# A change to a kernel

A Trainium2 kernel in Tile for eight cores. Each change is traced through the code before it is run; then its result is given, and at the end why.

## The inputs

From the reference program:

~~~python
D_MODEL = 1024
BATCH = 1
SEQ = 256
DEPTH = 2
HEAD_DIM = 64
ROPE_THETA = 10000.0
RMS_EPS = 1e-6
A_HEADS = 8
A_KV = 1
A_WINDOW = 128
A_QBLOCK = 128
B_HEADS = 8
B_KV = 2
CMP_LEN = 32
CMP_STRIDE = 16
CMP_HIDDEN = 256
SLC_LEN = 64
SLC_TOPN = 8
WIN_LEN = 512
B_QBLOCK = 128
FORCE_BONUS = 1e4
C_HEADS = 16
MOBA_BLOCK = 256
MOBA_TOPK = 3
C_QBLOCK = 32
A_QW = A_HEADS * HEAD_DIM
A_KVW = A_KV * HEAD_DIM
B_QW = B_HEADS * HEAD_DIM
B_KVW = B_KV * HEAD_DIM
B_GATEW = 3 * B_HEADS
C_W = C_HEADS * HEAD_DIM
EVEN_SIZES = (A_QW, A_KVW, A_KVW, A_QW, B_QW, B_KVW, B_KVW, B_KVW, B_KVW, B_KVW, B_KVW, B_GATEW, B_QW)
EVEN_WIDTH = A_QW + 2 * A_KVW + A_QW + B_QW + 6 * B_KVW + B_GATEW + B_QW
EVEN_OUT = A_QW + B_QW
ODD_SIZES = (C_W, C_W, C_W, C_W)
ODD_WIDTH = 4 * C_W
N_EVEN = (DEPTH + 1) // 2
N_ODD = DEPTH // 2
kernel_name = "hybrid_swa_nsa_moba_adaln_trunk"
_drawn_inputs = setup_float32
def setup_float32(seed: int = 0) -> dict:
    key = jax.random.key(0)
    ks = jax.random.split(key, 20)
    nrm = lambda k, shape, sc: jax.random.normal(k, shape, jnp.float32) * sc
    d = D_MODEL
    fl = CMP_LEN * HEAD_DIM
    return {
        "x": nrm(ks[0], (BATCH, SEQ, d), 1.0),
        "c": nrm(ks[1], (BATCH, d), 1.0),
        "w_ada": nrm(ks[2], (DEPTH, d, 3 * d), 0.5 * d ** -0.5),
        "b_ada": nrm(ks[3], (DEPTH, 3 * d), 0.01),
        "norm_g": 1.0 + nrm(ks[4], (DEPTH, d), 0.02),
        "w_in_even": nrm(ks[5], (N_EVEN, d, EVEN_WIDTH), d ** -0.5),
        "a_sinks": nrm(ks[6], (N_EVEN, A_HEADS), 0.5),
        "cmp_pe_k": nrm(ks[7], (N_EVEN, CMP_LEN, HEAD_DIM), 0.1),
        "cmp_w1_k": nrm(ks[8], (N_EVEN, fl, CMP_HIDDEN), fl ** -0.5),
        "cmp_w2_k": nrm(ks[9], (N_EVEN, CMP_HIDDEN, HEAD_DIM), CMP_HIDDEN ** -0.5),
        "cmp_pe_v": nrm(ks[10], (N_EVEN, CMP_LEN, HEAD_DIM), 0.1),
        "cmp_w1_v": nrm(ks[11], (N_EVEN, fl, CMP_HIDDEN), fl ** -0.5),
        "cmp_w2_v": nrm(ks[12], (N_EVEN, CMP_HIDDEN, HEAD_DIM), CMP_HIDDEN ** -0.5),
        "w_out_even": nrm(ks[13], (N_EVEN, EVEN_OUT, d), EVEN_OUT ** -0.5),
        "w_in_odd": nrm(ks[14], (N_ODD, d, ODD_WIDTH), d ** -0.5),
        "w_out_odd": nrm(ks[15], (N_ODD, C_W, d), C_W ** -0.5),
        "final_g": 1.0 + nrm(ks[16], (d,), 0.02),
    }
def setup_float32(seed=0):
    import zlib
    import numpy as np
    out = dict(_drawn_inputs(seed))
    spreads = {}
    factors = {'b_ada': 8.0,
     'norm_g': 8.0,
     'a_sinks': 8.0,
     'cmp_pe_k': 8.0,
     'cmp_w1_k': 4.694,
     'cmp_w2_k': 4.795,
     'cmp_pe_v': 8.0,
     'final_g': 2.865}
    for name, (base, spread) in spreads.items():
        noise = np.random.default_rng([zlib.crc32(name.encode()), seed]).standard_normal(out[name].shape)
        drawn = base * np.exp(spread * noise) if base else spread * noise
        out[name] = __import__('jax').numpy.asarray(drawn.astype(out[name].dtype))
    for name, factor in factors.items():
        out[name] = (out[name] * factor).astype(out[name].dtype)
    return out
def setup_inputs():
    return {k: jnp.asarray(v).astype(jnp.bfloat16) for k, v in setup_float32(0).items()}
~~~

## The kernel

This version passes the check below. Parts that the changes do not touch are left out, as marked.

~~~python
import numpy as np
import ml_dtypes
from concourse import mybir
import concourse.bass as bass
DT = mybir.dt
F32, F16, BF = DT.float32, DT.float16, DT.bfloat16
ALU = mybir.AluOpType
ACTF = mybir.ActivationFunctionType
AX = mybir.AxisListType
GROUPS = [list(range(8))]
NEG = -1e30
EPS = 1e-6
RB, RC, RSC = -3.3344550716194297, 4.9975207018395285, 7.091915587226941
NULL = -1e20
def _run(chains):
    heap = [(t, n, g) for n, (t, g) in enumerate(chains)]
    while heap:
        heap.sort(key=lambda e: (e[0], e[1]))
        t, n, g = heap.pop(0)
        try:
            heap.append((t + next(g), n, g))
        except StopIteration:
            pass
def input_shard_spec():
    cores = ("core_a", "core_b", "hbm")
# ... lines 26 to 55 left out
def kernel(tc, ins, outs):
# ... lines 57 to 65 left out
    with tc.sbuf_pool(name="sb", bufs=1) as sb, \
         tc.sbuf_pool(name="wk", bufs=2) as wk, \
         tc.psum_pool(name="pp", bufs=4) as pp, \
         tc.psum_pool(name="pt", bufs=2) as pt, \
         tc.psum_pool(name="pq", bufs=1) as pq, \
         tc.psum_pool(name="pw", bufs=1) as pw:
        def S(shape, dt, name):
            return sb.tile(shape, dt, name=name)
        def bank(pool, dt, name):
            n = 512 if dt == F32 else 1024
            tag = {id(pp): "pp", id(pt): "pt", id(pq): "pq"}[id(pool)]
            return pool.tile([128, n], dt, name=name, tag=tag)
        V, A, P, T = nc.vector, nc.scalar, nc.gpsimd, nc.tensor
        warm = pw.tile([128, 512], F32, name="warm")
# ... lines 80 to 86 left out
        def heat(n):
            for _ in range(n):
                T.matmul(warm[:], wsrc[:, 0:128], wsrc[:], start=True, stop=True)
        SYNC = mybir.DependencyInfo(mybir.DependencyClass.Sync, mybir.DependencyReason.SCHED_ONLY)
        gate = {}
        def gated(key, eng, fn):
            gate.setdefault(key, []).append((eng, fn))
        def release(key, after=None):
            trig = after
            for eng, fn in gate.pop(key, []):
                o, i_ = fn()
                d = eng.dma_start(out=o, in_=i_)
                tc.add_manual_dep(d.ins, (trig or cc.last_trigger).ins.name, SYNC, reason="loads behind the exchange")
# ... lines 100 to 104 left out
        def adasrc(l, h):
            return (wada[l][:, 4 * h:4 * h + 4, :],
                    ins["w_ada"][l, :, :].rearrange("(p k) c -> p k c", k=8)[:, 4 * h:4 * h + 4, :])
# ... lines 108 to 115 left out
        for i in range(2):
            sy.dma_start(out=x_sb[:, i, :], in_=ins["x"][0, 128 * i:128 * i + 128, :])
        A.activation(tanh0[:], wsrc[:, bass.ds(pida, 1)], ACTF.Tanh)
        w0 = S([128, 8, 387], BF, "w0")
        we = ins["w_in_even"]
# ... lines 121 to 124 left out
        def w0src(pos, n, off):
            return (w0[:, :, pos:pos + n], we[0, :, bass.ds(off, n)].rearrange("(k p) c -> p k c", p=128))
# ... lines 127 to 147 left out
        for h in range(2):
            gated("EK", sy, lambda h=h: adasrc(1, h))
        w1 = S([128, 8, 4, 128], BF, "w1")
        def w1src(j, a=0, b=8):
            return (w1[:, a:b, j, :],
                    ins["w_in_odd"][0, 128 * a:128 * b, bass.ds(pid * 128 + 1024 * j, 128)].rearrange("(k p) c -> p k c", p=128))
        for i, n in enumerate("kv"):
# ... lines 155 to 171 left out
        def rtab(t, i, u, a=0, b=64):
            return rope[:, t, i, a:b].unsqueeze(1).broadcast_to([128, u, b - a])
# ... lines 174 to 180 left out
        def rsqrt(y, parts, n):
            m = wk.tile([128, 1], F32, name="rq_m" + n)
            d = wk.tile([128, 8], F32, name="rq_d" + n)
            u = wk.tile([128, 1], F32, name="rq_u" + n)
            w = wk.tile([128, 1], F32, name="rq_w" + n)
            V.tensor_scalar(d[:], parts, RSC / 1024, RSC * EPS / 8, ALU.mult, ALU.add, accum_out=m[:])
            yield 200
            V.tensor_scalar(u[:].bitcast(DT.int32), m[:].bitcast(DT.int32), -0.5, 0x5F3759DF, ALU.mult, ALU.add)
            yield 200
            V.scalar_tensor_tensor(w[:], u[:], m[:], u[:], ALU.mult, ALU.mult)
            yield 200
            V.scalar_tensor_tensor(w[:], w[:], RB, w[:], ALU.add, ALU.mult)
            yield 200
            V.scalar_tensor_tensor(y, w[:], RC, u[:], ALU.add, ALU.mult)
            yield 200
            return m[:]
# ... lines 197 to 206 left out
        e2s = [S([128, 128], F16, f"e2s{i}") for i in range(2)]
        e2 = [S([128, 8, 128], F16, f"e2{i}") for i in range(2)]
        ess = [S([128, 1], F32, f"ess{i}") for i in range(2)]
        es = [S([128, 8, 1], F32, f"es{i}") for i in range(2)]
# ... lines 211 to 221 left out
        P.memset(g4[:], 1.0)
        va1 = S([128, 2, 2, 65], F16, "va1")
        P.memset(va1[:, :, :, 64:65], 1.0)
        E = mybir.EngineType
        bufs = [e0, f0, ec] + ek + e1 + e2 + es + e3 + e4 + et
        with tc.collective(replica_groups=GROUPS, sems=len(bufs), shared_outs=[b[:] for b in bufs]) as cc, \
             tc.manual_schedule(engines={E.PE, E.DVE, E.Activation, E.Pool}):
            sems = list(cc.sems)
            def gather(dst, src, pat="R p f -> S p R f"):
                s = sems.pop(0)
                n = cc.remote_dma_broadcast_einops(dst[:], src[:], remote_sem=s, repeat=pat)
                cc.wait_inc(s, n, acquire=[dst[:]])
            ct = S([128, 8], F32, "ct")
            A.activation(ct[:], c_sb[:], ACTF.Tanh, scale=0.5)
            V.tensor_scalar(ct[:], ct[:], 0.5, 0.5, ALU.mult, ALU.add)
            cf = S([128, 8], F32, "cf")
# ... lines 238 to 243 left out
            adap = {}
            def adamm(l, ks=range(8)):
                if ks[0] == 0:
                    adap[l] = bank(pp if l else pq, F32, f"ada{l}")
                ps = adap[l]
                for k in ks:
                    for j in range(3):
                        last["ada"] = T.matmul(ps[:, 2 * j:2 * j + 2], wada[l][:, k, 128 * j:128 * j + 128], ch[:, k, :],
                                 start=k == 0 and j == 0, stop=k == 7, skip_group_check=True)
            def adaout(l, dst):
                pv = adap[l][:, 0:6].rearrange("p (j t) -> p j t", t=2)
                tm = S([128, 3], F32, f"adat{l}")
                last["tm"] = V.tensor_tensor(tm[:], pv[:, :, 0], rc[:, 16 + 3 * l:19 + 3 * l], ALU.add)
                yield
                V.tensor_tensor(dst[:], pv[:, :, 1], tm[:], ALU.add)
            xt = S([128, 8, 256], BF, "xt")
            def xtr(i):
                for h in range(2):
                    ps = bank(pp if i else pt, BF, f"xt{i}{h}")
                    for k in range(4):
                        T.transpose(ps[:, 128 * k:128 * k + 128], x_sb[:, i, 512 * h + 128 * k:512 * h + 128 * k + 128], idb[:])
                    last["xt"] = (V.tensor_copy if h else A.copy)(xt[:, 4 * h:4 * h + 4, 128 * i:128 * i + 128],
                                                                  ps[:, 0:512].rearrange("p (k r) -> p k r", k=4))
            heat(8)
            rps = bank(pp, BF, "rps")
            T.transpose(rps[:, 0:22], rw[0:22, :], idb[0:22, 0:22])
            V.tensor_copy(rc[:], rps[:, 0:22])
            adamm(0)
            for _ in adaout(0, e0s):
                pass
            gather(e0, e0s)
            release("E0", last["tm"])
            xtr(0)
            xtr(1)
            gps0 = bank(pp, F32, "gram")
            for i in range(2):
                r = slice(128 * i, 128 * i + 128)
                for k in range(8):
                    T.matmul(gps0[:, r], xt[:, k, r], xt[:, k, r], start=k == 0 and i == 0, stop=k == 7, skip_group_check=True)
            ssx = S([128, 2], F32, "ssx")
            rs0 = S([128, 2], F32, "rs0")
# ... lines 285 to 314 left out
            def modulate(k):
                V.tensor_scalar(hh[:, k, :], xt[:, k, :], G0[:, 1, k:k + 1], None, ALU.mult)
                if k in (0, 2, 3, 5, 6):
                    A.activation(hl[:, k, :], xt[:, k, :], ACTF.Copy, scale=G0[:, 2, k:k + 1])
                elif k in (4, 7):
                    P.tensor_scalar(hl[:, k, :], xt[:, k, :], G0[:, 2, k:k + 1], None, ALU.mult)
                else:
                    V.tensor_scalar(hl[:, k, :], xt[:, k, :], G0[:, 2, k:k + 1], None, ALU.mult)
# ... lines 323 to 327 left out
            for _ in rq0:
                pass
            swb = S([128, 387], F32, "swb")
            swp = bank(pq, F32, "swp")
            for k in range(8):
                T.matmul(swp[:, 0:128], sh0[:, k:k + 1].broadcast_to([128, 128]), w0[:, k, 0:128], start=k == 0, stop=k == 7)
            pk = bank(pp, F32, "pk")
            pqq = bank(pp, F32, "pqq")
            def proj(p, lo, hi, ks=range(8), each=None):
                n = hi - lo
                for k in ks:
                    for i in range(2):
                        for h in (hh, hl):
                            T.matmul(p[:, n * i:n * i + n], h[:, k, 128 * i:128 * i + 128], w0[:, k, lo:hi],
                                     start=k == 0 and i == 0 and h is hh, stop=k == 7 and h is hl, skip_group_check=True)
            proj(pk, 0, 128)
            A.copy(swb[:, 0:128], swp[:, 0:128])
            proj(pqq, 128, 256, range(6))
            hz = S([128, 8, 256], F16, "hz")
            for k in range(8):
                if k in (1, 4, 7):
                    P.tensor_scalar(hz[:, k, :], xt[:, k, :], G0[:, 0, k:k + 1], None, ALU.mult)
                else:
                    A.activation(hz[:, k, :], xt[:, k, :], ACTF.Copy, scale=G0[:, 0, k:k + 1])
            swq = bank(pp, F32, "swq")
            for k in range(8):
                T.matmul(swq[:, 0:128], sh0[:, k:k + 1].broadcast_to([128, 128]), w0[:, k, 128:256], start=k == 0, stop=k == 7)
# ... lines 355 to 361 left out
            def kchain(i):
# ... lines 363 to 377 left out
                yield 350
                tk = bank(pq if i else pt, F16, f"tk{i}")
                T.transpose(tk[:, 0:128], skk[:, i, :], idh[:])
                ekc[i] = V.tensor_copy(eks[i][:, 0:128], tk[:, 0:128])
                yield 1
            rps2 = bank(pt, BF, "rps2")
            T.transpose(rps2[:, 0:54], rw[:], idb[0:54, 0:54])
            peT = S([128, 32], BF, "peT")
# ... lines 386 to 396 left out
            release("EK", ekc[0])
            swz = bank(pp, F32, "swz")
            for k in range(8):
                T.matmul(swz[:, 0:131], sh0[:, k:k + 1].broadcast_to([128, 128]), w0[:, k, 256:387], start=k == 0, stop=k == 7)
            A.copy(swb[:, 256:387], swz[:, 0:131])
            pz = bank(pp, F32, "pz")
            for k in range(8):
                for i in range(2):
                    T.matmul(pz[:, 131 * i:131 * i + 131], hz[:, k, 128 * i:128 * i + 128], w0[:, k, 256:387],
                             start=k == 0 and i == 0, stop=k == 7, skip_group_check=True)
            hp = bank(pq, F32, "hp")
            for n in range(2):
                for m in range(16):
                    T.matmul(hp[64 * n:64 * n + 64, 0:15], w1c[:, n, m, :],
                             peT[:, 16 * n + m:16 * n + m + 1].broadcast_to([128, 15]),
                             start=m == 0, stop=False, skip_group_check=True)
            own = S([128, 5], F32, "own")
            gate0, gate1, G1 = own[:, 0:1], own[:, 1:2], own[:, 4:5]
            sh1 = S([128, 8], F16, "sh1")
            st = S([128, 2, 2, 192], F16, "st")
            TQ = S([128, 2, 4, 128], F16, "TQ")
            prq = S([128, 2, 2, 64], F32, "prq")
            tqs = []
            def tqcopy(i):
                A.activation(TQ[:, i].rearrange("p u d -> p (u d)"), tqs[i][:, 0:512], ACTF.Copy, scale=0.125)
            for i in range(2):
                V.scalar_tensor_tensor(prq[:, i].rearrange("p u d -> p (u d)"), pqq[:, 128 * i:128 * i + 128],
# ... lines 424 to 427 left out
            dg0 = S([128, 128], F32, "dg0")
            A.activation(dg0[:], idf, ACTF.Copy, scale=gate0)
            gr0 = S([128, 128], F32, "gr0")
            wo0g = S([128, 8, 128], F16, "wo0g")
            def qrope(i):
                q1 = wk.tile([128, 2, 64], F32, name="q1")
                q2 = wk.tile([128, 2, 64], F32, name="q2")
                qr = wk.tile([128, 2, 64], F32, name="qr")
                P.tensor_tensor(q1[:], prq[:, i], rtab(0, i, 2), ALU.mult)
                V.tensor_tensor(q2[:, :, 0:32], prq[:, i, :, 32:64], rtab(1, i, 2, 0, 32), ALU.mult)
                V.tensor_tensor(q2[:, :, 32:64], prq[:, i, :, 0:32], rtab(1, i, 2, 32, 64), ALU.mult)
                V.tensor_tensor(qr[:], q1[:], q2[:], ALU.add)
                qrs.append(qr)
            def qhilo(i):
                V.tensor_copy(st[:, i, :, 0:64], qrs[i][:])
                yield 1
                V.tensor_copy(st[:, i, :, 128:192], qrs[i][:])
                V.tensor_tensor(st[:, i, :, 64:128], qrs[i][:], st[:, i, :, 0:64], ALU.subtract)
                yield 1
            def qtr(i):
                ps = bank(pt, F16, f"tq0{i}")
                for n, (u, o) in enumerate([(0, 0), (0, 64), (1, 0), (1, 64)]):
                    T.transpose(ps[:, 128 * n:128 * n + 128], st[:, i, u, o:o + 128], idh[:])
                tqs.append(ps)
# ... lines 452 to 459 left out
            def zevac():
                for i in range(2):
                    A.activation(prz[:, i, :], pz[:, 131 * i:131 * i + 131], ACTF.Copy, scale=rs0[:, i:i + 1])
            def zadd():
                P.tensor_tensor(prz[:], prz[:], swb[:, 256:387].unsqueeze(1).broadcast_to([128, 2, 131]), ALU.add)
            def ztanh():
                A.activation(ez[:], prz[:], ACTF.Tanh, scale=0.5)
            def zgate_a():
                P.tensor_scalar(ez[:], ez[:], 0.5, 0.5, ALU.mult, ALU.add)
                P.tensor_copy(g4[:, :, 0:3], ez[:, :, 128:131])
            def zgate_b():
                P.tensor_tensor(sz[:].rearrange("p i b d -> p i (b d)"), prz[:, :, 0:128], ez[:, :, 0:128], ALU.mult)
            shb = S([128, 512], F16, "shb")
            wog = S([128, 8, 128], F16, "wog")
            cTs = [S([128, 128], F16, f"cT{n}") for n in range(2)]
# ... lines 475 to 484 left out
            zadd()
            vps = bank(pt, F16, "vps")
            q0 = qhilo(0)
            for _ in q0:
                pass
            heat(2)
            qtr(0)
# ... lines 492 to 500 left out
            def hidden(n):
                for m in range(16):
                    T.matmul(hp[64 * n:64 * n + 64, 0:15], w1c[:, n, m, :], cTs[n][:, m:m + 113:8],
                             start=False, stop=m == 15, skip_group_check=True)
            hidden(0)
            hidden(1)
            g0p = bank(pt, F32, "g0p")
            T.matmul(g0p[:, 0:128], onesf[:], dg0[:], start=True, stop=True)
            st0 = [{}, {}]
            x1 = S([128, 2, 128], F32, "x1")
            rs1 = S([128, 2], F32, "rs1")
            qkT = [S([128, 256], F16, f"qkT{i}") for i in range(2)]
            F = {}
            def outmm(i):
                yp = yp0s[i]
                for r in range(8):
                    T.matmul(yp[:, 0:128], wo0g[:, r, :], e1[i][:, r, :], start=False, stop=r == 7, skip_group_check=True)
                return yp
            def resid0(i):
                yp0s[i] = yp = bank(pp, F32, f"yp{i}")
                T.matmul(yp[:, 0:128], idb[:], xt[:, bass.ds(pidt, 1), 128 * i:128 * i + 128].rearrange("p o f -> p (o f)"),
                         start=True, stop=False, skip_group_check=True)
            yp0s = {}
            def scoreS(i):
                nk = 128 * (i + 1)
                st0[i]["S"] = sS = bank(pp, F32, f"sS{i}")
                st0[i]["sv3"] = sv3 = sS[:, 0:2 * nk].rearrange("p (b k) -> p b k", b=2)
                for kb in (range(i, -1, -1)):
                    o = sv3[:, :, 128 * kb:128 * kb + 128]
                    if kb == i:
                        T.matmul(o, idb[:], mdiag2, start=True, stop=False, skip_group_check=True)
                    for t in range(2):
                        T.matmul(o, TQ[:, i, 2 + t, :], ek[kb][:, bass.ds(sq4 + 2, 2), 0:128],
                                 start=False, stop=t == 1, skip_group_check=True)
                st0[i]["nm"] = wk.tile([128, 3], F32, name="nm")
                st0[i]["pr"] = wk.tile([128, 3, 256], F16, name="pr")
                st0[i]["esk"] = wk.tile([128, 1], F32, name="esk")
            def scoreA(i):
                st0[i]["A"] = sA = bank(pp, F32, f"sA{i}")
                first = True
                for kb in range(i + 1):
                    o = slice(128 * kb, 128 * kb + 128)
                    T.matmul(sA[:, o], idb[:], mdiag if kb == i else mprev, start=first, stop=False, skip_group_check=True)
                    first = False
                    for t in range(2):
                        T.matmul(sA[:, o], TQ[:, i, t, :], ek[kb][:, 0, 0:128], start=False, stop=t == 1, skip_group_check=True)
            def redS(i):
                V.tensor_reduce(st0[i]["nm"][:, 0:2], st0[i]["sv3"], AX.X, ALU.max, negate=True)
            def redA(i):
                nm = st0[i]["nm"]
                V.tensor_reduce(nm[:, 2:3], st0[i]["A"][:, 0:128 * (i + 1)], AX.X, ALU.max, negate=True)
                V.tensor_scalar(nm[:, 2:3], nm[:, 2:3], snkf[:, 1:2], None, ALU.min)
            def expS(i):
                for b in range(2):
                    A.activation(st0[i]["pr"][:, b, 0:128 * (i + 1)], st0[i]["sv3"][:, b, :], ACTF.Exp, bias=st0[i]["nm"][:, b:b + 1])
            def expA(i):
                nm = st0[i]["nm"]
                A.activation(st0[i]["pr"][:, 2, 0:128 * (i + 1)], st0[i]["A"][:, 0:128 * (i + 1)], ACTF.Exp, bias=nm[:, 2:3])
                A.activation(st0[i]["esk"][:], nm[:, 2:3], ACTF.Exp, bias=snkf[:, 0:1])
            def ptr(i, bs, pool=pt):
                if "pT" not in st0[i]:
                    st0[i]["pT"] = wk.tile([128, 6, 128], F16, name="pT")
                tp = bank(pool, F16, f"tp{i}{bs[0]}")
                for b in bs:
                    st0[i]["tp", b] = (tp, bs[0])
                    for kb in range(i + 1):
                        n = (b - bs[0]) * (i + 1) + kb
                        T.transpose(tp[:, 128 * n:128 * n + 128], st0[i]["pr"][:, b, 128 * kb:128 * kb + 128], idh[:])
            def pcopy(i, e, lo, hi):
                nk = 128 * (i + 1)
                tp, b0 = st0[i]["tp", lo]
                e(st0[i]["pT"][:, lo * (i + 1):hi * (i + 1), :].rearrange("p k q -> p (k q)"), tp[:, nk * (lo - b0):nk * (hi - b0)])
            def pvmm(i):
                st0[i]["pv"] = pv = bank(pp, F32, f"pv{i}")
                for b in range(3):
                    for kb in range(i + 1):
                        v = ek[kb][:, 0, 128:193] if b == 2 else \
                            ek[kb][:, bass.ds(sq4 + 2 + b, 1), 128:193].rearrange("p o f -> p (o f)")
                        T.matmul(pv[:, 65 * b:65 * b + 65], st0[i]["pT"][:, b * (i + 1) + kb, :], v,
                                 start=b == 0 and kb == 0, stop=kb == i, skip_group_check=True)
            def norm_a(i):
                for _ in norm_a1(i):
                    pass
            def norm_a1(i):
                pvv = st0[i]["pv"][:, 0:195].rearrange("p (b d) -> p b d", b=3)
                st0[i]["den"] = den = wk.tile([128, 3], F32, name="den")
                V.tensor_copy(den[:, 0:2], pvv[:, 0:2, 64])
                V.tensor_tensor(den[:, 2:3], pvv[:, 2, 64:65], st0[i]["esk"][:], ALU.add)
                yield
                V.reciprocal(den[:], den[:])
                yield
                V.tensor_tensor(den[:], den[:], g4[:, i, 1:4], ALU.mult)
            def norm_b(i):
                for _ in norm_b1(i):
                    pass
            def norm_b1(i):
                pvv = st0[i]["pv"][:, 0:195].rearrange("p (b d) -> p b d", b=3)
                den = st0[i]["den"]
                st0[i]["ob"] = ob = wk.tile([128, 128], F16, name="ob")
                st0[i]["o3"] = o3 = wk.tile([128, 3, 64], F32, name="o3")
                V.tensor_tensor(o3[:, 0:3:2, :], pvv[:, 0:3:2, 0:64], den[:, 0:3:2].unsqueeze(2).broadcast_to([128, 2, 64]), ALU.mult)
                yield
                V.scalar_tensor_tensor(o3[:, 1, :], pvv[:, 1, 0:64], den[:, 1:2], o3[:, 0, :], ALU.mult, ALU.add)
                V.tensor_tensor(ob[:, 64:128], o3[:, 2, :], sz[:, i, 1], ALU.mult)
            def fin1(i):
                o3 = st0[i]["o3"]
                V.scalar_tensor_tensor(o3[:, 1, :], pcv[:, i, 0:64], dc[:, i:i + 1], o3[:, 1, :], ALU.mult, ALU.add)
                yield
                ob = st0[i]["ob"]
                V.tensor_tensor(ob[:, 0:64], o3[:, 1, :], sz[:, i, 0], ALU.mult)
                op = bank(pt, F16, f"op{i}")
                T.transpose(op[:, 0:128], ob[:], idh[:])
                yield
                A.copy(e1s[i][:], op[:, 0:128])
                gather(e1[i], e1s[i])
            qrope(1)
            A.activation(hu[:], hp[:, 0:15], ACTF.Square)
            for _ in qhilo(1):
                pass
            V.scalar_tensor_tensor(hu[:], hu[:], 1.0 / 0.044715, hp[:, 0:15], ALU.add, ALU.mult)
            A.activation(hu[:], hu[:], ACTF.Tanh, scale=0.7978845608028654 * 0.044715)
            ztanh()
            zgate_a()
            zgate_b()
            A.copy(gr0[:], g0p[:, 0:128])
            scoreS(0)
            qtr(1)
            scoreA(0)
            tqcopy(1)
            V.scalar_tensor_tensor(hx[:], hu[:], 1.0, hp[:, 0:15], ALU.add, ALU.mult)
            V.tensor_scalar(hg[:, 0, :], hx[:], 0.5, None, ALU.mult)
            V.scalar_tensor_tensor(hg[:, 1, :], hx[:], 0.5, hg[:, 0, :], ALU.mult, ALU.subtract)
            kp = bank(pq, F32, "kp")
            for t in range(2):
                T.matmul(kp[0:64, 0:15], w2c[0:64, :], hg[0:64, t, :], start=t == 0, stop=t == 1, skip_group_check=True)
            T.matmul(kp[0:15, 64:128], hg[64:128, 0, :], w2c[64:128, :], start=True, stop=True, skip_group_check=True)
            adamm(1, range(4))
            V.tensor_copy(ecs[0:64, 0:15], kp[0:64, 0:15])
            V.tensor_copy(ecs[0:15, 16:80], kp[0:15, 64:128])
            ecl = V.tensor_tensor(ecs[64:128, 0:15], kp[0:64, 0:15], ecs[0:64, 0:15], ALU.subtract)
            gather(ec, ecs)
            release("EC", ecl)
            redS(0)
            scoreS(1)
            scoreA(1)
            redA(0)
            redS(1)
            redA(1)
            expS(0)
            expA(0)
            ptr(0, (0, 1, 2))
            pcopy(0, V.tensor_copy, 0, 3)
            expS(1)
            for r in range(8):
                P.tensor_tensor(wo0g[:, r, :], wo0[:, r, :], gr0[:], ALU.mult)
            sC = bank(pq, F32, "sC")
            T.matmul(sC[:, 0:32], idb[:], mcmp, start=True, stop=False, skip_group_check=True)
            for i in range(2):
                for t in range(2):
                    for r in range(4):
                        T.matmul(sC[:, 16 * i:16 * i + 16], TQ[:, i, 2 + t, :],
                                 ec[:, bass.ds(sq4 + r, 1), 0:16].rearrange("p o f -> p (o f)"),
                                 start=False, stop=t == 1 and r == 3, skip_group_check=True)
            heat(1)
            pvmm(0)
            V.tensor_reduce(nmc[:], sC[:, 0:32].rearrange("p (i c) -> p i c", i=2), AX.X, ALU.max, negate=True)
            for i in range(2):
                A.activation(pc[:, 16 * i:16 * i + 16], sC[:, 16 * i:16 * i + 16], ACTF.Exp, bias=nmc[:, i:i + 1])
            expA(1)
            na0 = norm_a1(0)
            next(na0)
            next(na0)
            tpc = bank(pt, F16, "tpc")
            for i in range(2):
                T.transpose(tpc[0:16, 128 * i:128 * i + 128], pc[:, 16 * i:16 * i + 16], idh[:])
            ptr(1, (0, 1))
            ptr(1, (2,), pp)
            pcopy(1, A.copy, 0, 2)
            pcopy(1, A.copy, 2, 3)
            V.tensor_copy(pcT[:], tpc[0:16, 0:256])
            next(na0, None)
            norm_b(0)
            pvc = bank(pq, F32, "pvc")
            for i in range(2):
                for r in range(4):
                    T.matmul(pvc[:, 65 * i:65 * i + 65], pcT[:, 128 * i:128 * i + 128],
                             ec[0:16, bass.ds(sq4 + r, 1), 16:81].rearrange("p o f -> p (o f)"),
                             start=i == 0 and r == 0, stop=r == 3, skip_group_check=True)
            pcv = pvc[:, 0:130].rearrange("p (i d) -> p i d", i=2)
            adamm(1, range(4, 8))
            pvmm(1)
            shc = S([128, 4], F16, "shc")
            def shmm():
                sp = bank(pt, F32, "shcp")
                for j in range(4):
                    for k in range(8):
                        T.matmul(sp[:, j:j + 1], w1[:, k, j, :], sh1[:, k:k + 1],
                                 start=k == 0 and j == 0, stop=k == 7, skip_group_check=True)
                return sp
            def shrow():
                sp = bank(pp, F32, "shp")
                for j in range(4):
                    T.matmul(sp[:, 128 * j:128 * j + 128], shc[:, j:j + 1].broadcast_to([128, 128]), idh[:],
                             start=j == 0, stop=True, skip_group_check=True)
                return sp
            heat(3)
            na = norm_a1(1)
            V.reciprocal(dc[:], pcv[:, :, 64])
            V.tensor_tensor(dc[:], dc[:], g4[:, :, 0], ALU.mult)
            ao = adaout(1, f0s)
            next(ao)
            f0v = fin1(0)
            next(f0v)
            next(ao, None)
            gather(f0, f0s)
            next(na)
            next(f0v)
            next(na)
            resid0(0)
            resid0(1)
            heat(2)
            next(f0v, None)
            next(na, None)
            f0f = f0[:].rearrange("p r j -> p (r j)")
            nb = norm_b1(1)
            next(nb)
            V.tensor_copy(sh1[:], f0f[:, 0:8])
            for _ in nb:
                pass
            f1v = fin1(1)
            next(f1v)
            scp = shmm()
            next(f1v)
            next(f1v, None)
            A.copy(shc[:], scp[:, 0:4])
            yps = [outmm(0)]
            for t in range(2):
                P.tensor_scalar(rq[:, t, :, 0, :], rope[:, t], 0.125, None, ALU.mult)
                P.tensor_copy(rq[:, t, :, 1, :], rope[:, t])
            V.tensor_copy(own[:, 2:3], f0f[:, bass.ds(pidv + 8, 1)])
            V.scalar_tensor_tensor(G1, own[:, 2:3], 1.0, own[:, 3:4], ALU.add, ALU.mult)
            V.tensor_copy(own[:, 1:2], f0f[:, bass.ds(pidv + 16, 1)])
            dg = S([128, 128], F32, "dg")
            V.tensor_scalar(dg[:], idf, gate1, None, ALU.mult)
            gr = S([128, 128], F32, "gr")
            def outp0(i):
                yp = yps[i]
                e2op = V.tensor_scalar(e2s[i][:], yp[:, 0:128], G1, None, ALU.mult)
                gather(e2[i], e2s[i])
                sqb = wk.tile([128, 128], BF, name="sqb")
                A.activation(sqb[:], yp[:, 0:128], ACTF.Square)
                A.copy(x1[:, i, :], yp[:, 0:128])
                sqs.append(sqb)
                return e2op
            def sumsq(i):
                sqb = sqs[i]
                ssp = bank(pq, F32, f"ssp{i}")
                T.matmul(ssp[:, 0:1], sqb[:], onesb[:], start=True, stop=True)
                op = A.copy(ess[i][:], ssp[:, 0:1])
                gather(es[i], ess[i])
                return op
            sqs = []
            outp0(0)
            shp = shrow()
            gps = bank(pt, F32, "gps")
            T.matmul(gps[:, 0:128], onesf[:], dg[:], start=True, stop=True)
            heat(2)
            sumsq(0)
            A.copy(gr[:], gps[:, 0:128])
            yps.append(outmm(1))
            outp0(1)
            pjs = [bank(pp, F32, f"pj{i}") for i in range(2)]
            ms = {}
            L = [{}, {}]
            qes = [S([128, 4, 64], F16, f"qe{i}") for i in range(2)]
            t1s = [S([128, 4, 64], F16, f"u1{i}") for i in range(2)]
            t2s = [S([128, 4, 64], F16, f"u2{i}") for i in range(2)]
            qks = [S([128, 256], F16, f"qk{i}") for i in range(2)]
            def rs(i):
                ms[i] = yield from rsqrt(rs1[:, i:i + 1], es[i][:].rearrange("p r o -> p (r o)"), "y")
            def inproj(i, ks):
                for k in ks:
                    T.matmul(pjs[i][:], e2[i][:, k, :], w1[:, k].rearrange("p j c -> p (j c)"), start=k == 0, stop=False, skip_group_check=True)
            def evac(i):
                V.scalar_tensor_tensor(qes[i][:].rearrange("p u d -> p (u d)"), pjs[i][:, 0:256], rs1[:, i:i + 1],
                                       shb[:, 0:256], ALU.mult, ALU.add)
            def shift(i):
                L[i]["sd"] = sd = wk.tile([128, 1], F32, name="sd")
                V.scalar_tensor_tensor(sd[:], ms[i], 1.0 / RSC, rs1[:, i:i + 1], ALU.mult, ALU.mult)
                dgs = wk.tile([128, 128], F16, name="dgs")
                A.activation(dgs[:], idh[:], ACTF.Copy, scale=sd[:])
                L[i]["dgs"] = dgs
            def shiftmm(i):
                dgs = L[i]["dgs"]
                T.matmul(pjs[i][:, 256:512], dgs[:], shb[:, 256:512], start=False, stop=True, skip_group_check=True)
            def rope1(i):
                qe, t1, t2 = qes[i], t1s[i], t2s[i]
                V.tensor_tensor(t1[:].rearrange("p (t u) d -> p t u d", t=2), qe[:].rearrange("p (t u) d -> p t u d", t=2),
                                rq[:, 0, i].unsqueeze(2).broadcast_to([128, 2, 2, 64]), ALU.mult)
                yield 200
                for a in (0, 32):
                    V.tensor_tensor(t2[:, :, a:a + 32].rearrange("p (t u) d -> p t u d", t=2),
                                    qe[:, :, 32 - a:64 - a].rearrange("p (t u) d -> p t u d", t=2),
                                    rq[:, 1, i, :, a:a + 32].unsqueeze(2).broadcast_to([128, 2, 2, 32]), ALU.mult)
                    yield 200
            def ropesum(i):
                V.tensor_tensor(qks[i][:].rearrange("p (u d) -> p u d", u=4), t1s[i][:], t2s[i][:], ALU.add)
            def qktr(i):
                qps = bank(pt, F16, f"qt{i}")
                for h in (1, 0):
                    T.transpose(qps[:, 128 * h:128 * h + 128], qks[i][:, 128 * h:128 * h + 128], idh[:])
                V.tensor_copy(qkT[i][:], qps[:, 0:256])
            def wogpart(rr):
                for r in rr:
                    P.tensor_tensor(wog[:, r, :], wo1[:, r, :], gr[:], ALU.mult)
            def vz(i):
                pj, sc = pjs[i], rs1[:, i:i + 1]
                L[i]["p1"] = p1 = wk.tile([128, 128], F32, name="p1")
                A.activation(va1[:, i, :, 0:64], pj[:, 256:384].rearrange("p (h d) -> p h d", h=2), ACTF.Copy, scale=sc)
                A.activation(p1[:], pj[:, 384:512], ACTF.Copy, scale=sc)
            def silu1(i):
                p1 = L[i]["p1"]
                ez = wk.tile([128, 128], F32, name="ez1")
                L[i]["sz"] = sz1 = wk.tile([128, 128], F32, name="sz1")
                A.activation(ez[:], p1[:], ACTF.Tanh, scale=0.5)
                P.tensor_scalar(ez[:], ez[:], 0.5, 0.5, ALU.mult, ALU.add)
                P.tensor_tensor(sz1[:], p1[:], ez[:], ALU.mult)
            def score1(i, pools):
                nk = 128 * (i + 1)
                ss = L[i]["s"] = []
                for h in range(2):
                    s = bank(pools[h], F32, f"s1{i}{h}")
                    T.matmul(s[:, nk - 128:nk], idb[:], mdiag, start=True, stop=False, skip_group_check=True)
                    ss.append(s)
                for h in range(2):
                    p = slice(64 * h, 64 * h + 64)
                    s = ss[h]
                    for kb in range(i + 1):
                        T.matmul(s[:, 128 * kb:128 * kb + 128], qkT[i][p, 0:128], qkT[kb][p, 128:256],
                                 start=False, stop=True, skip_group_check=True)
            def red1(i):
                L[i]["nm"] = nm = wk.tile([128, 2], F32, name="nm1")
                for h in range(2):
                    V.tensor_reduce(nm[:, h:h + 1], L[i]["s"][h][:, 0:128 * (i + 1)], AX.X, ALU.max, negate=True)
            def exp1(i):
                nk = 128 * (i + 1)
                L[i]["pr"] = pr = wk.tile([128, 2, 256], F16, name="pr1")
                for h in range(2):
                    A.activation(pr[:, h, 0:nk], L[i]["s"][h][:, 0:nk], ACTF.Exp, bias=L[i]["nm"][:, h:h + 1])
            def ptr1(i, h, e):
                nk = 128 * (i + 1)
                if h == 0:
                    L[i]["pT"] = wk.tile([128, 4, 128], F16, name="pT1")
                tp = bank(pt, F16, f"tq{i}{h}")
                for kb in range(i + 1):
                    T.transpose(tp[:, 128 * kb:128 * kb + 128], L[i]["pr"][:, h, 128 * kb:128 * kb + 128], idh[:])
                e(L[i]["pT"][:, h * (i + 1):(h + 1) * (i + 1), :].rearrange("p k q -> p (k q)"), tp[:, 0:nk])
            def pv1(i):
                L[i]["pv"] = pv = bank(pp, F32, f"pw{i}")
                for h in range(2):
                    for kb in range(i + 1):
                        T.matmul(pv[:, 65 * h:65 * h + 65], L[i]["pT"][:, h * (i + 1) + kb, :], va1[:, kb, h, :],
                                 start=h == 0 and kb == 0, stop=kb == i, skip_group_check=True)
            def o1(i):
                pvv = L[i]["pv"][:, 0:130].rearrange("p (b d) -> p b d", b=2)
                den = wk.tile([128, 2], F32, name="den1")
                V.reciprocal(den[:], pvv[:, :, 64])
                L[i]["o2"] = o2 = wk.tile([128, 128], F16, name="o2")
                for h in range(2):
                    V.scalar_tensor_tensor(o2[:, 64 * h:64 * h + 64], pvv[:, h, 0:64], den[:, h:h + 1],
                                           L[i]["sz"][:, 64 * h:64 * h + 64], ALU.mult, ALU.mult)
            def send1(i):
                op = bank(pt, F16, f"oq{i}")
                T.transpose(op[:, 0:128], L[i]["o2"][:], idh[:])
                A.copy(e3s[i][:], op[:, 0:128])
                gather(e3[i], e3s[i])
            inproj(0, range(3))
            release("E2", sumsq(1))
            A.copy(shb[:], shp[:])
            inproj(0, range(3, 8))
            _run([(0, rs(0))])
            shift(0)
            r1 = rs(1)
            next(r1)
            next(r1)
            evac(0)
            rp0 = rope1(0)
            for _ in range(3):
                next(r1, None)
                next(rp0)
            wogpart(range(3))
            inproj(1, range(8))
            next(r1, None)
            shift(1)
            ropesum(0)
            evac(1)
            qktr(0)
            shiftmm(0)
            heat(1)
            shiftmm(1)
            vz(0)
            score1(0, (pp, pp))
            for _ in rope1(1):
                pass
            ropesum(1)
            vz(1)
            wogpart(range(3, 6))
            silu1(0)
            silu1(1)
            wogpart(range(6, 8))
            red1(0)
            heat(1)
            qktr(1)
            exp1(0)
            score1(1, (pp, pp))
            ptr1(0, 0, A.copy)
            red1(1)
            ptr1(0, 1, A.copy)
            heat(2)
            pv1(0)
            exp1(1)
            o1(0)
            ptr1(1, 0, A.copy)
            ptr1(1, 1, V.tensor_copy)
            yqs = []
            def resid1(i):
                yqs.append(bank(pp, F32, f"y1{i}"))
                T.matmul(yqs[i][:, 0:128], x1[:, i, :], idf, start=True, stop=False, skip_group_check=True)
            resid1(0)
            send1(0)
            pv1(1)
            resid1(1)
            heat(2)
            o1(1)
            send1(1)
            def tail(i):
                yq = yqs[i]
                for r in range(8):
                    T.matmul(yq[:, 0:128], e3[i][:, r, :], wog[:, r, :], start=False, stop=r == 7, skip_group_check=True)
                s2 = wk.tile([128, 128], F32, name="s2")
                A.activation(s2[:], yq[:, 0:128], ACTF.Square, accum_out=ets[i][:])
            def tail2(i):
                V.tensor_tensor(e4s[i][:], yqs[i][:, 0:128], fg[:], ALU.mult)
                gather(et[i], ets[i])
                gather(e4[i], e4s[i])
            rf = [S([128, 1], F32, f"rf{i}") for i in range(2)]
            fo = [S([128, 8, 128], BF, f"fo{i}") for i in range(2)]
            def rsf(i):
                yield from rsqrt(rf[i][:], et[i][:].rearrange("p r o -> p (r o)"), "z")
            def store(i):
                sy.dma_start(out=out[0, 128 * i:128 * i + 128, :], in_=fo[i][:].rearrange("p r c -> p (r c)"))
            tail(0)
            tail2(0)
            r0 = rsf(0)
            next(r0)
            next(r0)
            tail(1)
            next(r0)
            tail2(1)
            next(r0)
            next(r0, None)
            A.activation(fo[0][:, 4:8, :], e4[0][:, 4:8, :], ACTF.Copy, scale=rf[0][:])
            r1 = rsf(1)
            for h in range(2):
                next(r1)
                V.tensor_scalar(fo[0][:, 2 * h:2 * h + 2, :], e4[0][:, 2 * h:2 * h + 2, :], rf[0][:], None, ALU.mult)
            store(0)
            for _ in r1:
                pass
            A.activation(fo[1][:, 6:8, :], e4[1][:, 6:8, :], ACTF.Copy, scale=rf[1][:])
            for a, b, h in ((0, 4, 0), (4, 6, 1)):
                V.tensor_scalar(fo[1][:, a:b, :], e4[1][:, a:b, :], rf[1][:], None, ALU.mult)
                sy.dma_start(out=out[0, 128:256, 512 * h:512 * h + 512],
                             in_=fo[1][:, 4 * h:4 * h + 4, :].rearrange("p r c -> p (r c)"))
~~~

## The check

Each version is built for the chip and then run in the instruction-level simulator with its race detector on. The run must end, and the outputs must be finite and agree with the reference within bounds. A version can fail by a data race, a semaphore race, a deadlock, NaN or inf, wrong values, a read of memory that it has not written, or a refusal by the build. The simulator fills memory that was never written with NaN and refuses most reads of bytes that still belong to an earlier tile. Tile gives a tile its slot at its first write; tiles of one tag take their slots in the order in which the code first writes them, while other ready work may be reordered; a deadlock over slots is found when the kernel is built. The race detector takes semaphore waits and drains, with what follows from them, as order. Queue order serves between TensorE's matmuls and transposes, except in the row-tile case below; on another engine it does not order a compute instruction's write after an earlier compute instruction's read, whatever the distance. It also counts as data races, when nothing orders them, two engines on one PSUM bank and 32-partition quadrant, reads included; two matmuls from different row tiles of one tiling mode into one bank and quadrant; and two Pool instructions in which different Q7 cores both read or both write the same 16 partitions, the cores being counted from each operand's start partition. A wait on an engine's compute instruction covers its earlier compute instructions. Most reads of SBUF or PSUM bytes last written under another tensor's name are refused, padding included.

## Change 1, to the kernel above

~~~diff
--- before.py
+++ after.py
@@ -769,7 +769,9 @@
             A.copy(gr[:], gps[:, 0:128])
             yps.append(outmm(1))
             outp0(1)
-            pjs = [bank(pp, F32, f"pj{i}") for i in range(2)]
+            pj0, pj1a, pj1b = (bank(pp, F32, f"pj{n}") for n in range(3))
+            qkp = [pj0[:, 0:256], pj1a[:, 0:256]]
+            vzp = [pj0[:, 256:512], pj1b[:, 0:256]]
             ms = {}
             L = [{}, {}]
             qes = [S([128, 4, 64], F16, f"qe{i}") for i in range(2)]
@@ -778,11 +780,11 @@
             qks = [S([128, 256], F16, f"qk{i}") for i in range(2)]
             def rs(i):
                 ms[i] = yield from rsqrt(rs1[:, i:i + 1], es[i][:].rearrange("p r o -> p (r o)"), "y")
-            def inproj(i, ks):
+            def inproj(i, o, a, b, ks):
                 for k in ks:
-                    T.matmul(pjs[i][:], e2[i][:, k, :], w1[:, k].rearrange("p j c -> p (j c)"), start=k == 0, stop=False, skip_group_check=True)
+                    T.matmul(o, e2[i][:, k, :], w1[:, k, a:b].rearrange("p j c -> p (j c)"), start=k == 0, stop=False, skip_group_check=True)
             def evac(i):
-                V.scalar_tensor_tensor(qes[i][:].rearrange("p u d -> p (u d)"), pjs[i][:, 0:256], rs1[:, i:i + 1],
+                V.scalar_tensor_tensor(qes[i][:].rearrange("p u d -> p (u d)"), qkp[i], rs1[:, i:i + 1],
                                        shb[:, 0:256], ALU.mult, ALU.add)
             def shift(i):
                 L[i]["sd"] = sd = wk.tile([128, 1], F32, name="sd")
@@ -792,7 +794,7 @@
                 L[i]["dgs"] = dgs
             def shiftmm(i):
                 dgs = L[i]["dgs"]
-                T.matmul(pjs[i][:, 256:512], dgs[:], shb[:, 256:512], start=False, stop=True, skip_group_check=True)
+                T.matmul(vzp[i], dgs[:], shb[:, 256:512], start=False, stop=True, skip_group_check=True)
             def rope1(i):
                 qe, t1, t2 = qes[i], t1s[i], t2s[i]
                 V.tensor_tensor(t1[:].rearrange("p (t u) d -> p t u d", t=2), qe[:].rearrange("p (t u) d -> p t u d", t=2),
@@ -806,18 +808,19 @@
             def ropesum(i):
                 V.tensor_tensor(qks[i][:].rearrange("p (u d) -> p u d", u=4), t1s[i][:], t2s[i][:], ALU.add)
             def qktr(i):
-                qps = bank(pt, F16, f"qt{i}")
+                L[i]["qps"] = qps = bank(pt, F16, f"qt{i}")
                 for h in (1, 0):
                     T.transpose(qps[:, 128 * h:128 * h + 128], qks[i][:, 128 * h:128 * h + 128], idh[:])
-                V.tensor_copy(qkT[i][:], qps[:, 0:256])
+            def qkcopy(i):
+                V.tensor_copy(qkT[i][:], L[i]["qps"][:, 0:256])
             def wogpart(rr):
                 for r in rr:
                     P.tensor_tensor(wog[:, r, :], wo1[:, r, :], gr[:], ALU.mult)
             def vz(i):
-                pj, sc = pjs[i], rs1[:, i:i + 1]
+                pj, sc = vzp[i], rs1[:, i:i + 1]
                 L[i]["p1"] = p1 = wk.tile([128, 128], F32, name="p1")
-                A.activation(va1[:, i, :, 0:64], pj[:, 256:384].rearrange("p (h d) -> p h d", h=2), ACTF.Copy, scale=sc)
-                A.activation(p1[:], pj[:, 384:512], ACTF.Copy, scale=sc)
+                A.activation(va1[:, i, :, 0:64], pj[:, 0:128].rearrange("p (h d) -> p h d", h=2), ACTF.Copy, scale=sc)
+                A.activation(p1[:], pj[:, 128:256], ACTF.Copy, scale=sc)
             def silu1(i):
                 p1 = L[i]["p1"]
                 ez = wk.tile([128, 128], F32, name="ez1")
@@ -874,36 +877,41 @@
                 T.transpose(op[:, 0:128], L[i]["o2"][:], idh[:])
                 A.copy(e3s[i][:], op[:, 0:128])
                 gather(e3[i], e3s[i])
-            inproj(0, range(3))
+            inproj(0, pj0[:], 0, 4, range(3))
             release("E2", sumsq(1))
             A.copy(shb[:], shp[:])
-            inproj(0, range(3, 8))
+            inproj(0, pj0[:], 0, 4, range(3, 8))
             _run([(0, rs(0))])
             shift(0)
+            shiftmm(0)
             r1 = rs(1)
+            for _ in range(3):
+                next(r1)
+            evac(0)
+            vz(0)
             next(r1)
-            next(r1)
-            evac(0)
+            inproj(1, qkp[1], 0, 2, range(8))
             rp0 = rope1(0)
-            for _ in range(3):
-                next(r1, None)
-                next(rp0)
+            next(rp0)
+            for _ in r1:
+                pass
+            shift(1)
+            next(rp0)
+            next(rp0)
             wogpart(range(3))
-            inproj(1, range(8))
-            next(r1, None)
-            shift(1)
+            evac(1)
             ropesum(0)
-            evac(1)
+            inproj(1, vzp[1], 2, 4, range(6))
             qktr(0)
-            shiftmm(0)
+            inproj(1, vzp[1], 2, 4, range(6, 8))
+            shiftmm(1)
             heat(1)
-            shiftmm(1)
-            vz(0)
-            score1(0, (pp, pp))
+            vz(1)
             for _ in rope1(1):
                 pass
+            qkcopy(0)
+            score1(0, (pp, pq))
             ropesum(1)
-            vz(1)
             wogpart(range(3, 6))
             silu1(0)
             silu1(1)
@@ -911,6 +919,7 @@
             red1(0)
             heat(1)
             qktr(1)
+            qkcopy(1)
             exp1(0)
             score1(1, (pp, pp))
             ptr1(0, 0, A.copy)
~~~

### Trace

1. Hunks in order.
 - Bank hunk: `pjs` (two `pp` banks) becomes `pj0, pj1a, pj1b` (three `pp` banks), with views `qkp` and `vzp`, each 256 F32 columns.
 - `inproj` takes an output view `o` and a `w1` range `a:b`. `evac` reads `qkp[i]`.
 - `shiftmm` writes `vzp[i]`.
 - `qktr` keeps its `pt` tile in `L[i]["qps"]`, and the copy moves to `qkcopy(i)`. `vz` reads columns 0:128 and 128:256 of `vzp[i]`.
 - Driver hunk: `shiftmm(0)` and `vz(0)` move earlier, row 1's projection splits in two, the trips of `r1` and `rp0` are redistributed, and `score1(0, (pp, pq))` uses `pq` for h=1.
 - Last hunk: `qkcopy(1)` after `qktr(1)`.

2. Shapes. For i=0, `inproj(0, pj0[:], 0, 4, ...)`: `w1[:, k, 0:4]` is [128,4,128], merged to 512 columns, into a 512-column bank. For i=1, `a:b` = 0:2 gives [128,2,128], so 256 columns into `pj1a[:, 0:256]`; 2:4 gives 256 into `pj1b[:, 0:256]`. Each output stays inside one 2 KiB bank. In `vz(0)`, `pj[:, 0:128]` of `pj0[:, 256:512]` is bank columns 256:384, which is j=2 as before; 128:256 is j=3. In `vz(1)`, j=2 sits at `pj1b` columns 0:128 and j=3 at 128:256. Data and columns match. Slicing a view of a view already occurs in `f0f[:, 0:8]`.

3. Accumulation bits. Does each bank get one opening matmul? `pj0`: k=0 of `range(3)` has start=True over 512 columns; `range(3, 8)` has no start. `pj1a`: start at k=0, eight matmuls. `pj1b`: start at k=0 of `range(6)`, then 6 and 7 without, then `shiftmm(1)` with `start=False` over the same 256 columns. By the Trainium skill on PSUM, a matmul without first_mm adds where the bit is set, and the k=0 matmul set it. `shiftmm(0)` adds to `pj0[:, 256:512]` after k=7 in PE order. `pj1a` never sees stop=True; in the old order `evac(0)` also read columns before any stop in that bank, and the skill says last_mm has no observable effect on hardware. Closed.

4. Generator counts. `rsqrt` has five yields, then returns. `rs(0)` is drained by `_run`, so `ms[0]` exists before `shift(0)`. `r1`: three trips issue `d`, `u` and the first `w`; one more issues the second `w`; `for _ in r1` issues the write of `rs1[:, 1:2]` and returns, setting `ms[1]`. `shift(1)` follows it and `evac(1)` comes later still. No bare `next(r1)` reaches StopIteration (four trips of five). `rope1(0)` has three yields: `next(rp0)` once, then twice, so all three writes (t1, t2 low, t2 high) are issued before `ropesum(0)`. `rope1(1)` is drained before `ropesum(1)`, after `evac(1)`.

5. Is `shiftmm(0)` too early? It reads `dgs` from `shift(0)` on the line before, and `shb`, written by `A.copy(shb[:], shp[:])` earlier. `vz(0)` follows it, so V and z include the shift. `evac(0)` takes only columns 0:256, which the shift leaves alone.

6. Bank sharing between engines. `pj0` sees PE writes, the DVE read in `evac(0)`, then ACT reads in `vz(0)`, with the last two adjacent. Could they collide as reads of one bank? They are accesses of one tile by different engines on the same bank, which Tile serializes; `outp0` has the same DVE-then-ACT form on `yp`. For row 1, `evac(1)` reads `pj1a` while PE writes `pj1b`: different banks.

7. `pp` slots (four), by first write: yp0=a, yp1=b, shp=c, pj0=d (pv1's bank, last read in `norm_b1(1)`). Next pj1a needs a: yp0's readers sit in `outp0(0)`, earlier. pj1b needs b: yp1's are in `outp0(1)`, earlier. s100 needs c: `shp` is read by `A.copy(shb...)`, earlier. s110 needs d: pj0's last readers are `evac(0)` and `vz(0)`, earlier. s111 needs a: pj1a's reader `evac(1)`, earlier. pw0 needs b: pj1b's reader `vz(1)`, earlier. y10 needs c: s100's last reader `exp1(0)`, earlier. pw1 needs d: `exp1(1)` precedes `pv1(1)`. y11 needs a: s111, also ended by `exp1(1)`. With three pj banks and both row-0 scores in `pp` a fifth would have been wanted early; h=1 in `pq` avoids that.

8. `pq` slot (one). The previous tile is `ssp1`, read by `A.copy(ess[i][:], ssp[:, 0:1])` inside `sumsq(1)`, long before `score1(0)`. s101 is written by the mask matmul with start=True over columns 0:128, then by the score matmul; `red1(0)` and `exp1(0)` read 0:128. Nothing later asks for `pq`. `bank` knows the tag for `pq`.

9. Row tiles. h=0 uses partitions 0:64 and h=1 uses 64:128; their outputs lie in different banks (c and `pq`). The two 64-row tiles therefore never share a bank.

10. `pt` slots (two). `gps` is read by `A.copy(gr...)`, earlier. qt0 is written in `qktr(0)` and read in `qkcopy(0)`; the only `pt` tile after it is qt1, in `qktr(1)`, in the other slot. tq00 in `ptr1(0, 0, ...)` needs qt0's slot, and `qkcopy(0)` is earlier. tq01 needs qt1's, released by `qkcopy(1)`, also earlier.

11. Engine order cycles. PE: inproj(0), shiftmm(0), inproj(1 qk), inproj(1 vz) 0..5, qktr(0), inproj 6..7, shiftmm(1), heat, score1(0), heat, qktr(1), score1(1). DVE: rs(0), sd0, r1 three ops, evac(0), r1, t1, r1 last, sd1, t2 twice, evac(1), ropesum(0), rope1(1), qkcopy(0), ropesum(1), red1(0), qkcopy(1), red1(1). qktr(0) waits for ropesum(0), which waits behind evac(1), which needs only inproj(1 qk), already ahead on PE. qkcopy(0) waits for qktr(0); score1(0) for qkcopy(0); qktr(1) for ropesum(1). ACT: dgs0, vz(0), dgs1, vz(1). vz(0) needs shiftmm(0), which needs dgs0, ahead. dgs1 needs sd1, and DVE reaches it without ACT's later work. All edges point backward in code order.

12. Exchanges. `es[1]` is read by r1's first op, and all cores send it in `sumsq(1)`, before the changed driver work. `e2[1]` is sent in `outp0(1)`. No gather moves behind a wait on a peer that needs it. The semaphore list is unchanged.

13. Reads of written data. `score1(0)` reads `qkT[0]` after `qkcopy(0)`; `score1(1)` reads `qkT[0]` and `qkT[1]` after `qkcopy(1)`. `L[i]["qps"]` is set before use. `wk` tiles `sd`, `dgs`, `p1` and `rq_*y` keep two uses each for two slots. No name `pjs` remains in use.

14. Weighing. No fault appeared. The riskiest new access is s101 in the single `pq` bank, together with the third pj bank in `pp`; it is closed by `op = A.copy(ess[i][:], ssp[:, 0:1])` for `pq` and by `evac(0)`/`vz(0)` standing before `score1(1, (pp, pp))` for `pp`. The arithmetic keeps its order of sums. The forecast is a pass.

Verdict before the run: it passes the check (chance of passing: 92 in 100).

### Result

The version passed the check.

## Why change 1 passed

A near version read memory that it had not written, or went out of bounds:

~~~text
concourse.bass_interp.WorkerFailure: Worker process crashed during simulation: 1 (exit code 1), 2 (exit code 1), 3 (exit code 1), 4 (exit code 1), 5 (exit code 1), 6 (exit code 1), 7 (exit code 1), 8 (exit code 1)
Worker 1 raised RuntimeError: Attempt to read data for sbuf tensor qkT0_645 (id: 117) accessed memory that's uninitialized
(The other workers' errors are in this exception's `raised`, and on stderr.)
~~~

From that version to this one:

~~~diff
--- before.py
+++ after.py
@@ -908,8 +908,8 @@
             heat(1)
             vz(1)
-            score1(0, (pp, pq))
             for _ in rope1(1):
                 pass
             qkcopy(0)
+            score1(0, (pp, pq))
             ropesum(1)
             wogpart(range(3, 6))
~~~

The easiest place to break was the split of the old `qktr`. Its copy `V.tensor_copy(qkT[i][:], L[i]["qps"][:, 0:256])` now lives in `qkcopy(i)` and is issued later than the transposes. `score1(0, (pp, pq))` reads `qkT[0][p, 0:128]` and `qkT[0][p, 128:256]`. In the passing version `qkcopy(0)` stands directly before `score1(0, (pp, pq))`, so the dependency tracking, which follows the order in which the code writes the instructions, sees a write and then a read, and makes the TensorE matmuls wait for the VectorE copy.

The near version has the same two calls the other way round. `qkT[0]` is written only by `qkcopy(0)`, so the score matmuls were traced with no earlier writer of `qkT[0]` and had no write of it to wait for. Its message says so: the read of `qkT0_645` "accessed memory that's uninitialized". The deciding rule, that such a read is refused, comes from the check and the message. That the dependency tracking gives a read no edge to a later-written write comes from how the code is traced. In the kernel before the change the copy sat inside `qktr(0)`, ahead of `score1(0, (pp, pp))`. For row 1, `qkcopy(1)` precedes `score1(1, (pp, pp))`, which also reads `qkT[0]`.

On a chip. No chip run of this version is shown, and a pass in the simulator leaves that open.

The trace in hindsight. The forecast was right. Step 13 decided it: "`score1(0)` reads `qkT[0]` after `qkcopy(0)`"; step 11 lists the same edge. Step 14 ranked the `pq` bank as riskiest, while the near run failed at the moved copy.

Step 7 is false at "a fifth would have been wanted early": with both row-0 scores in `pp`, h=1 would take `pj0`'s slot, whose readers `evac(0)` and `vz(0)` already precede `score1(0)`; four slots suffice (not run). Step 11 is false at "which needs only inproj(1 qk)": `evac(1)` also reads `rs1[:, 1:2]` and `shb`, both written earlier. Step 12 is false at "before the changed driver work": the changed `inproj(0, pj0[:], 0, 4, range(3))` precedes `sumsq(1)`, harmlessly. Step 10 is loose at "the only `pt` tile after it is qt1": qt1 is the next one, and the tiles of `ptr1` and `send1` follow, as the step itself goes on to say in part; its slot conclusion holds.

The pass settles the bank doubts for the simulator only.

To carry over. When a helper that transposes and copies is split so that the copy is issued later, check for each row that the copy's call stands above the first call that reads its destination.
